# A change to a kernel

A Trainium2 kernel in raw Bass. Each change is traced through the code before it is run; then its result is given, and at the end why.

## The inputs

From the reference program:

~~~python
D_MODEL = 1024
BATCH = 1
SEQ = 512
DEPTH = 2
N_MIXERS = 2
N_SSD_LAYERS = (DEPTH + 1) // 2
N_HGRN_LAYERS = DEPTH // 2
SSD_EXPAND = 2
SSD_D_INNER = SSD_EXPAND * D_MODEL
SSD_HEAD_DIM = 64
SSD_N_HEADS = SSD_D_INNER // SSD_HEAD_DIM
SSD_N_GROUPS = 4
SSD_HEADS_PER_GROUP = SSD_N_HEADS // SSD_N_GROUPS
SSD_D_STATE = 128
SSD_CONV_WIDTH = 4
SSD_CHUNK = 128
SSD_BC_DIM = SSD_N_GROUPS * SSD_D_STATE
SSD_CONV_DIM = SSD_D_INNER + 2 * SSD_BC_DIM
SSD_IN_DIM = SSD_D_INNER + SSD_CONV_DIM + SSD_N_HEADS
HGRN_EXPAND = 128
HGRN_N_HEADS = D_MODEL // HGRN_EXPAND
HGRN_HEAD_V = D_MODEL // HGRN_N_HEADS
HGRN_CHUNK = 64
HGRN_IN_DIM = 4 * D_MODEL
D_FF = 4 * D_MODEL
PLE_DIM = 256
DEEPNORM_ALPHA = (2.0 * DEPTH) ** 0.25
DEEPNORM_BETA = (8.0 * DEPTH) ** -0.25
LN_EPS = 1e-5
RMS_EPS = 1e-5
DEPTH_2 = 1
N_MEM = 256
MIX_WIDTH = D_MODEL
MEM_HEADS = 4
MEM_WIDTH = MIX_WIDTH // 4
MEM_HEAD_DIM = MEM_WIDTH // MEM_HEADS
MAIN_WIDTH = MIX_WIDTH - MEM_WIDTH
MLA_HEADS = 12
def setup_inputs(seed=0):
    out = dict(first_inputs(seed))
    for name, value in second_inputs(seed + 1).items():
        if name != "x":
            out[name + "_2"] = value
    return out
def setup_inputs(seed=0):
    import zlib
    import numpy as np
    out = dict(_drawn_inputs(seed))
    spreads = {}
    factors = {'ssd_conv_b': 6.378,
     'ssd_d': 8.0,
     'ssd_norm_w': 8.0,
     'hgrn_norm_w': 8.0,
     'norm_g_l0_2': 8.0,
     'q_norm_g_l0_2': 8.0,
     'kv_norm_g_l0_2': 8.0,
     'mem_norm_g_l0_2': 8.0,
     'final_norm_g_2': 2.785}
    for name, (base, spread) in spreads.items():
        noise = np.random.default_rng([zlib.crc32(name.encode()), seed]).standard_normal(out[name].shape)
        drawn = base * np.exp(spread * noise) if base else spread * noise
        out[name] = __import__('jax').numpy.asarray(drawn.astype(out[name].dtype))
    for name, factor in factors.items():
        out[name] = (out[name] * factor).astype(out[name].dtype)
    return out
~~~

## The kernel

This version passes the check below. Parts that the changes do not touch are left out, as marked.

~~~python
from contextlib import ExitStack
import numpy as np
import concourse.bass as bass
from concourse import mybir
ALU = mybir.AluOpType
ACT = mybir.ActivationFunctionType
AX = mybir.AxisListType
F32 = mybir.dt.float32
I32 = mybir.dt.int32
F32R = mybir.dt.float32r
ds = bass.ds
P = 128
T = 512
NT = T // P
D = 1024
KD = D // P
HALF = 512
NHALF = D // HALF
# ... lines 19 to 34 left out
KS = S_IN // P
# ... lines 36 to 44 left out
QK = NOPE + ROPE
# ... lines 46 to 54 left out
A_CW, A_CB, A_ROWS = 0, TAPS * CONV_BLOCKS, (TAPS + 1) * CONV_BLOCKS
B_G, B_B, B_SN, B_NG, B_MG, B_QG, B_KG, B_HG = 0, 32, 64, 80, 88, 96, 99, 101
B_ROWS = 102
QUARTERS = 4
MLP_UNITS = ("up0", "up1", "down0", "down1")
# ... lines 60 to 78 left out
class Banks:
    def __init__(self):
        self.before = [0] * 8
        self.table = {}
    def stage(self, stage, uses, turns=1):
        per = [0] * 8
        for name, b in uses:
            self.table[stage, name] = (b, self.before[b] + per[b], b)
            per[b] += 1
        for name, b in uses:
            bank, first, _ = self.table[stage, name]
            self.table[stage, name] = (bank, first, per[bank])
        for b in range(8):
            self.before[b] += per[b] * turns
    def at(self, stage, name, i=0):
        bank, first, per = self.table[stage, name]
        return bank, first + i * per
def first_and_last(k, n):
    return {"start": k == 0, "stop": k == n - 1}
def build(nc, x, p, cst, par_a, par_b, w_ssd, w_dt, dt_bias, a_log, d_skip, w_ssd_out, w_hgrn, w_hgrn_out,
          ln_g, ln_b, w_mlp1, w_mlp2, w_gate, w_proj, mem, pos, w_mla, w_uq, w_ukv, w_mem, w_mla_out, fin_g, out):
    with ExitStack() as ctx:
# ... lines 101 to 106 left out
        rn = sb("rn", [P, NT, D])
# ... lines 108 to 120 left out
        psum = ctx.enter_context(nc.psum_tensor("psum", [P, 8, HALF], F32))
# ... lines 122 to 124 left out
        at = [0]
# ... lines 126 to 137 left out
        at[0] = 0
# ... lines 139 to 171 left out
        yT = [Mh[:].rearrange("p a b -> p (a b)")[:, 0:KS * P].rearrange("p (k l) -> p k l", k=KS),
# ... lines 173 to 175 left out
        def part(name, first, *shape):
            return nc.alloc_sbuf_tensor_at(name, [P, *shape], F32R, offset=arena_base + 4 * first)
        f_hi, f_lo = part("f_hi", 5632, KD, T), part("f_lo", 13824, KD, T)
# ... lines 179 to 182 left out
        at[0] = 0
# ... lines 184 to 190 left out
        at[0] = 9728
# ... lines 192 to 205 left out
        at[0] = 0
# ... lines 207 to 216 left out
        at[0] = at_pre
# ... lines 218 to 225 left out
        at[0] = max(at[0], at_post)
# ... lines 227 to 239 left out
        gate = rn
# ... lines 241 to 246 left out
        input_low = sem("input_low")
# ... lines 248 to 256 left out
        norm_ready = sem("norm_ready")
# ... lines 258 to 266 left out
        banks = Banks()
        banks.stage("start", [("par", 0), ("par_b", 1)] + [(("x", t, h), 2 + (2 * t + h) % 4) for t in range(NT) for h in range(2)]
                    + [(("p", i, k), 6 + k) for i in range(DEPTH) for k in range(KP)])
        banks.stage("dt", [("dt", 0), ("acs", 1), ("tot", 2), ("acsT", 3)])
        banks.stage("ssd", [("B", 0), ("C", 1), (("acs", 0), 4), (("acs", 1), 5), (("acs", 2), 6), (("acs", 3), 7),
                            (("x", 0), 2), (("acs", 4), 4), (("acs", 5), 5), (("acs", 6), 6), (("acs", 7), 7),
                            (("x", 1), 3), (("xt", 0), 4), (("x", 2), 0), ("CB", 2), ("BT", 3), (("xt", 1), 5),
                            (("x", 3), 1), (("xt", 2), 6), (("z", 0), 0), (("xt", 3), 7), (("z", 1), 1),
                            (("z", 2), 2), (("z", 3), 3), (("st", 0), 4), (("st", 1), 5), (("st", 2), 6),
                            (("yd", 0), 7), (("yd", 1), 4), (("yo", 1), 7), (("yd", 2), 5), (("yo", 2), 4),
                            (("yd", 3), 6), (("yo", 3), 5)], S_GROUPS)
        banks.stage("yT", [((t, g), 4 + g) for t in range(NT) for g in range(S_GROUPS)])
        def norm_banks(stage):
            banks.stage(stage, [((t, h), 4 + (2 * t + h) % 4) for t in range(NT) for h in range(2)])
        def out_banks(stage):
            banks.stage(stage, [(t, t) for t in range(NT)], NHALF)
        def mlp_banks(i):
            banks.stage(f"mlp{i}", [((kind, m), (4, 0)[u % 2] + m) for u, kind in enumerate(MLP_UNITS) for m in range(4)], QUARTERS)
            norm_banks(f"norm{i}1")
        def ple_banks(i):
            banks.stage(f"gate{i}", [((h, t), 4 * h + t) for h in range(NHALF) for t in range(NT)])
            banks.stage(f"proj{i}", [((h, t), 4 * h + t) for t in range(NT) for h in range(NHALF)])
        out_banks("ssd_out")
        norm_banks("norm00")
        mlp_banks(0)
        ple_banks(0)
        norm_banks("turn0")
        banks.stage("hgrn", [(n, b) for n, b in (("q", 0), ("f", 1), ("vg0", 2), ("vg1", 3))]
                    + [(("lev", n), 4 + n % 2) for n in range(LEVELS + 1)]
                    + [("kt", 6), (("st", 0), 7), (("st", 1), 6), (("st", 2), 7), ("o", 6), ("ot", 7)], H_HEADS)
        banks.stage("hgrn_out", [((h, t), (4, 0)[h] + t) for h in range(NHALF) for t in range(NT)])
        norm_banks("norm10")
        mlp_banks(1)
        ple_banks(1)
        banks.stage("memT", [((m, h), 2 * m + h) for m in range(MT) for h in range(2)])
        banks.stage("memkv", [(("k", c), c) for c in range(2)] + [(("v", m), 2 + m) for m in range(MT)])
        norm_banks("norm_mla")
        banks.stage("cq", [(t, t) for t in range(NT)])
        banks.stage("ckv", [(t, t) for t in range(NT)])
        banks.stage("lora", [(("q", t), 4 + t) for t in range(NT)] + [(("kv", t), 4 + t) for t in range(NT)])
        banks.stage("qm", [(c, c) for c in range(2)])
        banks.stage("mgate", [((h, t), t) for h in range(NHALF) for t in range(NT)])
        banks.stage("uq", [((n, t), t) for n in range(3) for t in range(NT)])
# ... lines 310 to 332 left out
        def slot_of(stage, n=0):
            return slots[(unit0[stage] + n) % 2]
        def as_k(s, cols=HALF):
            return s[:, 0:4096 // cols * cols].rearrange("p (k n) -> p k n", n=cols)
        LAND = 4 * 16
        def landed(pe, stage, n=0, i=0, per=0):
            u = unit0[stage] + n
            pe.wait_ge(units_landed[u % 2], LAND * (u // 2 + 1) + i * (LAND * (per // 2)))
        def wait_taken(eng, stage, name, i=0):
            b, n = banks.at(stage, name, i)
            eng.wait_ge(bank_free[b], n + 1)
        def wait_full(eng, stage, name, i=0):
# ... lines 345 to 347 left out
        def wait_filled_before(eng, stage, name, i=0):
# ... lines 349 to 355 left out
        def _(sp):
            def slot_free(stage, n=0, i=0, per=0):
                u = unit0[stage] + n
                if stage in in_parts and u - 2 in split_units:
                    sp.wait_ge(low_made, (split_units.index(u - 2) + 1) * KD + i * (per * KD))
                    sp.sem_inc(sig("slot_given"), 1)
                elif stage == "mlp0" and n == 1:
                    wait_full(sp, "ssd_out", NT - 1, NHALF - 1)
                elif stage == "hgrn_out" or stage == "hgrn" and per:
                    head = n if stage == "hgrn" else H_HEADS + n
                    sp.wait_ge(sig("cols_low"), 3 * (head - 1) + i * (3 * per))
                    sp.sem_inc(sig("slot_given"), 1)
                elif u >= 2:
                    sp.wait_ge(units_begun, u + i * per)
# ... lines 370 to 395 left out
            def load_group(g, first):
# ... lines 397 to 401 left out
                for c in range(4):
                    sp.dma_start(as_k(slots[0])[:, 2 * c:2 * c + 2, :],
                                 w3[:, 2 * c:2 * c + 2, ds(g * HALF + S_X, HALF)]).then_inc(units_landed[0], 16)
# ... lines 405 to 407 left out
                for c in range(4):
                    sp.dma_start(as_k(slots[1])[:, 2 * c:2 * c + 2, :],
                                 w3[:, 2 * c:2 * c + 2, ds(g * HALF + S_Z, HALF)]).then_inc(units_landed[1], 16)
# ... lines 411 to 416 left out
            def load_mlp(i):
                def up(j, n, q):
                    load((P, KD, HALF), rows_cols(w_mlp1[i], 0, (q + j) * (2 * HALF) + n * HALF, HALF), f"mlp{i}", 4 * j + n, q, 4)
                def down(h, q):
                    load((P, KD, HALF), rows_cols(w_mlp2[i], q * D, h * HALF, HALF), f"mlp{i}", 2 + h, q, 4)
# ... lines 422 to 441 left out
            def load_head(n, i, per):
                s, done = slot_free("hgrn", n, i, per)
                for c in range(4):
                    first = c * D + n * P + (i * (2 * P) if per else 0)
                    sp.dma_start(as_k(s)[:, :, c * P:(c + 1) * P],
                                 wh[:, :, ds(first, P) if per else slice(first, first + P)]).then_inc(done, 16)
# ... lines 448 to 479 left out
        def _(pe):
            def claim(stage, name, i=0):
                b, n = banks.at(stage, name, i)
                if not isinstance(n, int) or n > 0:
                    pe.wait_ge(bank_free[b], n)
                return b
            def turn(b, cols, src, kp=P, mp=P):
                return pe.transpose(psum[0:mp, b, cols:cols + kp], src, con[0:kp, C_ID:C_ID + kp])
            def turn_rows(stage, src, t, wait_sem, n):
                pe.wait_ge(wait_sem, n)
                for h in range(2):
                    b = claim(stage, (t, h))
                    for c in range(4):
                        m = turn(b, c * P, src[:, t, (4 * h + c) * P:(4 * h + c + 1) * P])
                    m.then_inc(bank_full[b], 1)
            norms = [0]
# ... lines 496 to 506 stand in the diff
                        wait_taken(pe, stage, name(t, h))
            pe.wait_ge(con_in, 16)
            for t in range(NT):
# ... lines 510 to 634 left out
            for t in range(NT):
                for g in range(S_GROUPS):
                    wait_taken(pe, "yT", (t, g))
            def times_out(stage, left, n_units_, h, static=False):
                for n in range(n_units_):
                    last = n == n_units_ - 1
                    landed(pe, stage, h * n_units_ + n)
                    w = as_k(slot_of(stage, h * n_units_ + n))
                    def tile(t, n=n, last=last, w=w):
                        b = t if n else claim(stage, t, h)
                        for k in range(KD):
                            m = pe.matmul(psum[:, b, :], left(n * KD + k, t), w[:, k, :],
                                          start=(n == 0 and k == 0), stop=(last and k == KD - 1))
                            if t == 0 and k == 0:
                                m.then_inc(units_begun, 1)
                        if last:
                            m.then_inc(bank_full[b], 1)
                    if last:
                        return tile
                    for t in range(NT):
                        tile(t)
            def out_and_norm(stage, norm, left, n_units_):
# ... lines 657 to 669 stand in the diff
                    if begins:
                        pe.wait_ge(low_made, first + (k + 1) + i * (per * KD))
                    if ready:
# ... lines 673 to 717 stand in the diff
                    for h in range(NHALF):
                        b = claim(f"proj{i}", (h, t))
                        for k in range(KP):
                            m = pe.matmul(psum[:, b, :], pT[:, i, k, t * P:(t + 1) * P], w[:, k, h * HALF:(h + 1) * HALF],
                                          **first_and_last(k, KP))
# ... lines 723 to 733 stand in the diff
                    pe.wait_ge(sig("cols_low"), h * 3 + (n + 1))
                def passes(out, hi_lo, k):
                    (still_hi, still_lo), (moving_hi, moving_lo) = hi_lo
                    for n_pass, (a, m_) in enumerate(((still_hi, moving_hi), (still_hi, moving_lo), (still_lo, moving_hi))):
                        m = pe.matmul(out, a, m_, start=k == 0 and n_pass == 0, stop=k == KD - 1 and n_pass == 2)
                        if n == 0 and k == 0 and n_pass == 0:
                            m.then_inc(units_begun, 1)
                    return m
                if n < 2:
                    b = claim("hgrn", "qf"[n], h)
                    cols = slice(n * P, (n + 1) * P)
                    for k in range(KD):
                        m = passes(psum[:, b, :], ((w_hi[:, k, cols], w_lo[:, k, cols]), (f_hi[:, k, :], f_lo[:, k, :])), k)
                    m.then_inc(bank_full[b], 1)
                else:
                    b = claim("hgrn", f"vg{n - 2}", h)
                    cols = slice(2 * P, 4 * P)
                    for tt in range(2):
                        tokens = slice((2 * (n - 2) + tt) * P, (2 * (n - 2) + tt + 1) * P)
# ... lines 753 to 827 left out
            hgrn_core(0, 0, first=True)
# ... lines 829 to 833 left out
            hgrn_core(1, 3, last=True)
            hgrn_turn(H_HEADS - 1)
            def hgrn_out(h, **results):
                times_parts("hgrn_out", h, lambda t, k: (o_hi[:, k, t * P:(t + 1) * P], o_lo[:, k, t * P:(t + 1) * P],
# ... lines 838 to 846 stand in the diff
                    b = claim("memT", (m_, h))
                    for c in range(4):
                        m = turn(b, c * P, mem_tok[:, m_, (4 * h + c) * P:(4 * h + c + 1) * P])
                    m.then_inc(bank_full[b], 1)
            for m_ in range(MT):
                for h in range(2):
                    wait_taken(pe, "memT", (m_, h))
# ... lines 854 to 862 left out
            for m_ in range(MT):
                b = claim("memkv", ("v", m_))
                for k in range(KD):
# ... lines 866 to 872 stand in the diff
                w = slot_of(unit, n)[:, 0:KD * cols].rearrange("p (k n) -> p k n", k=KD)
                for t in range(NT):
                    b = claim(stage, name(t))
                    for k in range(KD):
                        m = pe.matmul(psum[:, b, 0:cols], fT[:, k, t * P:(t + 1) * P], w[:, k, :], **first_and_last(k, KD))
# ... lines 878 to 927 left out
            def weigh(stage, name, i, nk, values, next_scores=None, turn_next=None, before=None):
                for t in range(NT + 1):
                    if t < NT:
                        if next_scores:
                            bs = claim(stage, name("next_s", t), i)
                        else:
                            wait_taken(pe, before, ("next_s", t))
# ... lines 935 to 981 left out
        def _(act):
# ... lines 983 to 1012 left out
            with act.Fori(0, S_GROUPS) as g:
# ... lines 1014 to 1018 left out
                def conv_start(n, name, blk):
                    act.drain()
                    b = full("ssd", name, g)
                    act.activation(cv[:, n % 3, :], psum[:, b, :], ACT.Identity, scale=col_a[:, ds(blk + (A_CW + 3 * CONV_BLOCKS), 1)],
                                   bias=col_a[:, ds(blk + A_CB, 1)]).then_inc(sig("conv_begun"), 1)
# ... lines 1024 to 1073 left out
            for t in range(NT):
                for g in (0, 2):
                    b = full("yT", (t, g))
                    for c in range(4):
                        k = 4 * g + c
                        m = act.mul(yT[t][:, k, :], psum[:, b, c * P:(c + 1) * P], col_b[:, B_SN + k:B_SN + k + 1])
                    m.then_inc(bank_free[b], 1)
            norms = [0]
            def split_high(stage, n=0, i=0, per=0, follows=True):
                landed(act, stage, n, i, per)
                u = part0[stage] + n
                for k in range(KD):
                    if follows:
                        act.wait_ge(blocks_begun, (u - 1) * KD + (k + 2) + i * (per * KD))
                    act.copy(w_hi[:, k, :], as_k(slot_of(stage, n))[:, k, :]).then_inc(high_made, 1)
            def input_parts(stage, t):
                for h in range(2):
# ... lines 1091 to 1103 stand in the diff
                            input_parts(stage, t - 1)
                    if t == 1 and meanwhile:
                        meanwhile()
            def mlp(i):
                stage = f"mlp{i}"
                def quarter(q, last=False):
                    for n in range(2):
                        done = KF * i + 4 * n
                        def relu(c):
                            if c == 3 or c == 0 and n == 1:
                                act.wait_ge(sig("hidden_low"), done + (1 if c else 0) + q * KD)
                            b = full(stage, (MLP_UNITS[n], c), q)
                            act.activation(sq[:, c % 3, :], psum[:, b, :], ACT.Relu).then_inc(bank_free[b], 1)
                        def high(c):
                            act.wait_ge(sig("squared"), done + (c + 1) + q * KD)
                            act.copy(hid_hi[:, 4 * n + c, :], sq[:, c % 3, :]).then_inc(sig("hidden_high"), 1)
                        for c in range(3):
                            relu(c)
                        high(0)
                        high(1)
                        relu(3)
                        high(2)
                        high(3)
                        split_high(stage, 2 + n, q, 4)
                    if not last:
                        for n in range(2):
                            split_high(stage, 4 + n, q, 4)
                split_high(stage, 1)
# ... lines 1132 to 1141 stand in the diff
                        act.activation(sg[:, t, h * HALF:(h + 1) * HALF], psum[:, b, :], ACT.Sigmoid).then_inc(bank_free[b], 1)
            norm("norm00", B_G, B_B, parts=True, meanwhile=lambda: split_high("mlp0", follows=False))
            mlp(0)
            ple(0)
            def split_cols_high(par, c):
                cols = slice(c * P, (c + 1 + (c == 2)) * P)
                act.copy(w_hi[:, :, cols], as_k(slot_of("hgrn", par))[:, :, cols]).then_inc(sig("cols_high"), 1)
            for t in range(NT):
                turned_out("turn0", t)
                input_parts("turn0", t)
# ... lines 1152 to 1156 left out
            def gates(par, h):
# ... lines 1158 to 1165 left out
                act.activation(f_t[:, 1, :], f_t[:, 0, :], ACT.Ln, bias=1.0).then_inc(sig("ln_ready"), 1)
# ... lines 1167 to 1174 left out
            def ends(par, h):
# ... lines 1176 to 1189 left out
            def out_root(h):
# ... lines 1191 to 1194 left out
                act.activation(hsq[:, 1, :], hsq[:, 0, :], ACT.Sqrt, scale=1.0 / P, bias=eps_h[:, 0:1]).then_inc(sig("oroot_ready"), 1)
# ... lines 1196 to 1231 left out
            hgrn_head(0, 0, first=True)
# ... lines 1233 to 1238 left out
            split_high("hgrn_out", follows=False)
            for k in range(H_HEADS):
                if k == H_HEADS - 1:
                    out_root(k)
                    out_turned(k)
# ... lines 1244 to 1251 stand in the diff
            act.activation(sinn, sinn, ACT.Sin)
            act.activation(cosn, cosn, ACT.Sin).then_inc(sig("trig_ready"), 1)
            for m_ in range(MT):
                act.wait_ge(sig("mem_ms"), m_ + 1)
                act.activation(ms[:, m_, 1:2], ms[:, m_, 0:1], ACT.Sqrt).then_inc(sig("mem_root"), 1)
            for m_ in range(MT):
                b = full("memT", (m_, 0))
                for c in range(4):
                    m = act.mul(memT[:, c, m_ * P:(m_ + 1) * P], psum[:, b, c * P:(c + 1) * P], col_b[:, B_MG + c:B_MG + c + 1])
# ... lines 1261 to 1264 left out
            for m_ in range(MT):
                b = full("memkv", ("v", m_))
                act.copy(v_mem[:, m_, :], psum[:, b, 0:MEM_W]).then_inc(bank_free[b], 1)
            norm("norm_mla", B_NG)
# ... lines 1269 to 1275 left out
            for h in range(NHALF):
                for t in range(NT):
                    b = full("mgate", (h, t))
                    act.activation(gate[:, t, h * HALF:(h + 1) * HALF], psum[:, b, :], ACT.Silu).then_inc(bank_free[b], 1)
# ... lines 1280 to 1288 left out
            def exp(nth, par, t, width, scale):
                act.wait_ge(sig("max_ready"), nth * NT + (t + 1))
                act.activation(prob[:, t % 2, 0:width], psum[:, t, 0:width], ACT.Exp, scale=scale,
                               bias=smx[:, par, 1, t:t + 1], accum_out=smx[:, par, 2, t:t + 1]).then_inc(bank_free[t], 1)
# ... lines 1293 to 1328 left out
        def _(dve):
# ... lines 1330 to 1358 left out
            dve.tensor_tensor(sp1, chunk_heads(b), heads_on_all(dbias), ALU.add).then_inc(bank_free[b], 1)
# ... lines 1360 to 1374 left out
            with dve.Fori(0, S_GROUPS) as g:
# ... lines 1376 to 1425 left out
                for c in range(NT - 1):
# ... lines 1427 to 1431 left out
                    if c:
                        dve.tensor_tensor(prev[:, c, :], prev[:, c, :], psum[:, b, :], ALU.add).then_inc(bank_free[b], 1)
# ... lines 1434 to 1437 left out
                for c in range(NT):
# ... lines 1439 to 1441 left out
                    dve.tensor_tensor(ybuf, psum[:, b, :], xr[:, c, :], ALU.add).then_inc(bank_free[b], 1)
# ... lines 1443 to 1451 left out
                    dve.tensor_tensor(ys[c][:, ds(g * HALF, HALF)], ybuf, zs[:, c, :], ALU.mult).then_inc(sig("y_gated"), 1)
# ... lines 1453 to 1486 left out
            def norm(t, src, dst, eps, centred, gain=None):
                n = NT * norms[0] + t + 1
                stats(src, t, eps, centred).then_inc(var_ready, 1)
                dve.wait_ge(root_ready, n)
                dve.reciprocal(ms[:, t, 2:3], ms[:, t, 1:2])
                dve.drain()
                if centred:
                    return dve.tensor_scalar(dst, src, mv[:, t, 0:1], ms[:, t, 2:3], ALU.subtract, ALU.mult)
                if gain is None:
                    return dve.tensor_scalar(dst, src, ms[:, t, 2:3], None, ALU.mult)
                return dve.scalar_tensor_tensor(dst, src, ms[:, t, 2:3], gain, ALU.mult, ALU.mult)
            inputs_split = [0]
            def split_low(stage, n=0, i=0, per=0):
                first = (part0[stage] + n) * KD
                for k in range(KD):
                    dve.wait_ge(high_made, first + (k + 1) + i * (per * KD))
                    dve.tensor_tensor(w_lo[:, k, :], as_k(slot_of(stage, n))[:, k, :], w_hi[:, k, :].bitcast(F32),
                                      ALU.subtract).then_inc(low_made, 1)
            def input_parts(t):
                dve.wait_ge(input_high, NT * inputs_split[0] + t + 1)
# ... lines 1507 to 1529 stand in the diff
                    dve.scalar_tensor_tensor(rn[:, t, cols], res[:, t, cols], ALPHA, psum[:, b, :], ALU.mult, ALU.add)\
# ... lines 1531 to 1537 stand in the diff
                    def low(c):
                        dve.wait_ge(sig("hidden_high"), (KF * i + 4 * n + c + 1) + q * KD)
                        dve.tensor_tensor(hid_lo[:, 4 * n + c, :], sq[:, c % 3, :], hid_hi[:, 4 * n + c, :].bitcast(F32),
                                          ALU.subtract).then_inc(sig("hidden_low"), 1)
                    for c in range(4):
                        if c == 3:
                            low(0)
                        wait_taken(dve, stage, (MLP_UNITS[n], c), q)
                        a = sq[:, c % 3, :]
                        dve.tensor_tensor(a, a, a, ALU.mult).then_inc(sig("squared"), 1)
                    for c in range(1, 4):
                        low(c)
                def add(t, h, q):
                    b = full(stage, (MLP_UNITS[2 + h], t), q)
                    cols = slice(h * HALF, (h + 1) * HALF)
                    dve.tensor_tensor(rn[:, t, cols], rn[:, t, cols], psum[:, b, :], ALU.add).then_inc(bank_free[b], 1)
                split_low(stage, 1)
                for t in range(NT):
                    dve.wait_ge(res_ready, NT * (2 * i) + t + 1)
                    dve.tensor_scalar(rn[:, t, :], res[:, t, :], ALPHA, None, ALU.mult)
                with dve.Fori(0, QUARTERS - 1) as q:
                    for n in range(2):
                        hidden(n, q)
                        split_low(stage, 2 + n, q, 4)
                    for h in range(NHALF):
                        dve.drain()
                        for t in range(NT):
                            add(t, h, q)
                        split_low(stage, 4 + h, q, 4)
                q = QUARTERS - 1
                for n in range(2):
                    hidden(n, q)
                    split_low(stage, 2 + n, q, 4)
# ... lines 1571 to 1580 stand in the diff
                        cols = slice(h * HALF, (h + 1) * HALF)
                        b = full(f"proj{i}", (h, t))
                        wait_taken(dve, f"gate{i}", (h, t))
                        dve.tensor_tensor(sg[:, t, cols], sg[:, t, cols], psum[:, b, :], ALU.mult).then_inc(bank_free[b], 1)
                    dve.drain()
                    dve.tensor_tensor(res[:, t, :], res[:, t, :], sg[:, t, :], ALU.add).then_inc(sig(f"ple_done{i}"), 1)
            mixer_and_norm("ssd_out", "norm00", B_G, B_B, lambda: split_low("mlp0"))
            mlp(0)
            ple(0)
            def split_cols_low(par, h, c):
                dve.wait_ge(sig("cols_high"), h * 3 + (c + 1))
                cols = slice(c * P, (c + 1 + (c == 2)) * P)
                dve.tensor_tensor(w_lo[:, :, cols], as_k(slot_of("hgrn", par))[:, :, cols], w_hi[:, :, cols].bitcast(F32),
# ... lines 1594 to 1653 left out
            def head_core(par, h, first=False, splits=True, last=False):
# ... lines 1655 to 1676 left out
                for c in range(NT - 1):
                    b = full("hgrn", ("st", c), h)
                    if c:
                        dve.scalar_tensor_tensor(state[:, c, :], state[:, c - 1, :], elast[:, c:c + 1], psum[:, b, 0:P],
                                                 ALU.mult, ALU.add).then_inc(bank_free[b], 1)
# ... lines 1682 to 1701 left out
            head_core(0, 0, first=True)
# ... lines 1703 to 1708 left out
            head_out(1, 7)
            split_low("hgrn_out")
            for k in range(H_HEADS):
# ... lines 1712 to 1719 stand in the diff
            dve.tensor_copy(posf, posi[:].bitcast(I32))
            dve.drain()
            freq = con[:, C_FREQ:C_FREQ + HR].unsqueeze(1).broadcast_to([P, NT, HR])
            dve.tensor_tensor(ang, posf.unsqueeze(2).broadcast_to([P, NT, HR]), freq, ALU.mult)
            dve.drain()
            for dst, quarter in ((sinn, 0.0), (cosn, 0.25)):
                dve.tensor_scalar(turns, ang, 1.0 / TWO_PI, quarter, ALU.mult, ALU.add)
                dve.drain()
                dve.tensor_scalar(turns, turns, MAGIC, None, ALU.add)
                dve.drain()
                dve.tensor_scalar(turns, turns, -MAGIC, None, ALU.add)
                dve.drain()
                dve.scalar_tensor_tensor(dst, turns, -PI_A, ang, ALU.mult, ALU.add)
                dve.drain()
                dve.scalar_tensor_tensor(dst, turns, -PI_B, dst, ALU.mult, ALU.add)
                dve.drain()
                dve.scalar_tensor_tensor(dst, turns, -PI_C, dst, ALU.mult, ALU.add)
# ... lines 1737 to 1744 left out
            for m_ in range(MT):
                stats(mem_tok[:, m_, :], m_, EPS, False).then_inc(sig("mem_ms"), 1)
                dve.wait_ge(sig("mem_root"), m_ + 1)
# ... lines 1748 to 1757 left out
            for t in range(NT):
                norm(t, res[:, t, :], rn[:, t, :], EPS, False).then_inc(norm_ready, 1)
# ... lines 1760 to 1773 left out
            for name, s, width, dst in (("cq", 0, Q_LORA, cq_n), ("ckv", 1, KV_LORA, ckv_n)):
                for t in range(NT):
# ... lines 1776 to 1783 left out
                    dve.tensor_scalar(r[:, 8:9], r[:, 7:8], EPS, None, ALU.add).then_inc(sig(f"{name}_ms"), 1)
# ... lines 1785 to 1860 left out
            for h in range(NHALF):
                for t in range(NT):
                    b = full("mla_out", t, h)
                    cols = slice(h * HALF, (h + 1) * HALF)
                    dve.tensor_tensor(rn[:, t, cols], res[:, t, cols], psum[:, b, :], ALU.add).then_inc(bank_free[b], 1)
                    if h == 1:
                        dve.drain()
                        norm(t, rn[:, t, :], res[:, t, :], EPS, False, gb[:, 0, :]).then_inc(sig("out_ready"), 1)
        @block.gpsimd
        def _(pool):
# ... lines 1871 to 1885 left out
            def residual(n):
                pool.wait_ge(gb_in, 32 * (n + 1))
                for t in range(NT):
                    pool.wait_ge(norm_ready, NT * n + t + 1)
                    pool.tensor_tensor(res[:, t, :], rn[:, t, :], gb[:, 0, :], ALU.mult).then_inc(sig("res_scaled"), 1)
                    pool.wait_ge(sig("res_scaled"), NT * n + t + 1)
                    pool.tensor_tensor(res[:, t, :], res[:, t, :], gb[:, 1, :], ALU.add).then_inc(res_ready, 1)
# ... lines 1893 to 1918 left out
            def head_rows(par, h):
                cols = slice(h * QK, (h + 1) * QK) if isinstance(h, int) else ds(h * QK, QK)
                pool.tensor_copy(hq[:, par, :, :], q_tok[:, :, cols]).then_inc(sig("hq_copied"), 1)
                pool.tensor_copy(hk[:, par, :, :], k_tok[:, :, cols]).then_inc(sig("head_rows"), 1)
# ... lines 1923 to 1972 left out
~~~

## The check

Each version is built for the chip and then run in the instruction-level simulator with its race detector on. The run must end, and the outputs must be finite and agree with the reference within bounds. A version can fail by a data race, a semaphore race, a deadlock, NaN or inf, wrong values, a read of memory that it has not written, or a refusal by the build. The simulator fills memory that was never written with NaN and refuses most reads of bytes that still belong to an earlier tile.

## Change 1, to the kernel above

~~~diff
--- before.py
+++ after.py
@@ -496,11 +496,12 @@
             def norm_turns(stage, after):
                 n = norms[0]
                 norms[0] += 1
-                for t in range(NT + 1):
-                    if t < NT and after is not None:
+                for t in range(NT):
+                    if after is not None:
                         after(t)
                     if t > 0:
                         turn_rows(stage, rn, t - 1, norm_ready, NT * n + t)
+                return lambda: turn_rows(stage, rn, NT - 1, norm_ready, NT * (n + 1))
             def wait_features(stage, name=lambda t, h: (t, h)):
                 for t in range(NT):
                     for h in range(2):
@@ -657,13 +658,15 @@
                 tile = times_out(stage, left, n_units_, 0)
                 for t in range(NT):
                     tile(t)
-                norm_turns(norm, times_out(stage, left, n_units_, 1))
-            out_and_norm("ssd_out", "norm00", lambda k, t: yT[t][:, k, :], 2)
+                return norm_turns(norm, times_out(stage, left, n_units_, 1))
+            last_turn = out_and_norm("ssd_out", "norm00", lambda k, t: yT[t][:, k, :], 2)
             inputs_split = [0]
-            def wait_input_parts():
+            def next_input():
+                before = NT * inputs_split[0]
                 inputs_split[0] += 1
-                pe.wait_ge(input_low, NT * inputs_split[0])
-            def times_parts(stage, n, operands, use, i=0, per=0, cs=range(4), begins=True, ends=True, ready=None):
+                return lambda n: pe.wait_ge(input_low, before + n)
+            def times_parts(stage, n, operands, use, i=0, per=0, cs=range(4), begins=True, ends=True, ready=None,
+                            cols=None):
                 first = (part0[stage] + n) * KD
                 bank = {}
                 for k in range(KD):
@@ -673,45 +676,56 @@
                         ready(k)
                     for c in cs:
                         if k == 0:
-                            bank[c] = claim(*use(c))
+                            bank[c] = claim(*use(c)) if cols is None or begins else banks.at(*use(c))[0]
                         still_hi, still_lo, moving_hi, moving_lo = operands(c, k)
                         for n_pass, (a, m_) in enumerate(((still_hi, moving_hi), (still_hi, moving_lo), (still_lo, moving_hi))):
-                            m = pe.matmul(psum[:, bank[c], :], a, m_, start=k == 0 and n_pass == 0,
+                            m = pe.matmul(psum[:, bank[c], cols or slice(0, HALF)], a, m_, start=k == 0 and n_pass == 0,
                                           stop=k == KD - 1 and n_pass == 2)
                             if c == cs[0] and n_pass == 0 and (begins if k == 0 else ends):
                                 m.then_inc(blocks_begun, 1)
                             if c == cs[0] and n_pass == 1 and k == 0 and begins:
                                 m.then_inc(units_begun, 1)
-                        if k == KD - 1:
+                        if k == KD - 1 and (cols is None or ends):
                             m.then_inc(bank_full[bank[c]], 1)
-            def mlp(i):
+            def mlp(i, last_turn):
                 stage = f"mlp{i}"
-                wait_input_parts()
-                def up(n, q):
+                input_ready = next_input()
+                def up(n, q, cols=None, **part):
+                    tokens = cols or slice(0, T)
                     times_parts(stage, n, lambda c, k: (w_hi[:, k, c * P:(c + 1) * P], w_lo[:, k, c * P:(c + 1) * P],
-                                                        f_hi[:, k, :], f_lo[:, k, :]),
-                                lambda c: (stage, (MLP_UNITS[n], c), q), q, 4)
+                                                        f_hi[:, k, tokens], f_lo[:, k, tokens]),
+                                lambda c: (stage, (MLP_UNITS[n], c), q), q, 4, cols=cols, **part)
                 def down(h, q, **results):
                     times_parts(stage, 2 + h, lambda t, k: (hid_hi[:, k, t * P:(t + 1) * P], hid_lo[:, k, t * P:(t + 1) * P],
                                                             w_hi[:, k, :], w_lo[:, k, :]),
                                 lambda t: (stage, (MLP_UNITS[2 + h], t), q), q, 4,
                                 ready=None if h else lambda k: pe.wait_ge(sig("hidden_low"), (KF * i + k + 1) + q * KD), **results)
+                input_ready(2)
+                up(0, 0, slice(0, T // 2), ends=False)
+                last_turn()
+                input_ready(NT)
+                up(0, 0, slice(T // 2, T), begins=False)
                 with pe.Fori(0, QUARTERS - 1) as q:
-                    for n in range(2):
-                        up(n, q)
+                    up(1, q)
                     for h in range(NHALF):
                         down(h, q)
+                    up(0, q + 1)
                 q = QUARTERS - 1
-                for n in range(2):
-                    up(n, q)
+                up(1, q)
                 down(0, q)
-                norm_turns(f"norm{i}1", lambda t: down(1, q, cs=(t,), begins=t == 0, ends=t == NT - 1))
-            def ple(i):
-                wait_input_parts()
-                for h in range(NHALF):
+                return norm_turns(f"norm{i}1", lambda t: down(1, q, cs=(t,), begins=t == 0, ends=t == NT - 1))
+            def ple(i, last_turn):
+                input_ready = next_input()
+                def gate_results(h, **results):
                     times_parts(f"gate{i}", h, lambda t, k: (f_hi[:, k, t * P:(t + 1) * P], f_lo[:, k, t * P:(t + 1) * P],
                                                              w_hi[:, k, :], w_lo[:, k, :]),
-                                lambda t, h=h: (f"gate{i}", (h, t)))
+                                lambda t: (f"gate{i}", (h, t)), **results)
+                for t in range(NT):
+                    input_ready(t + 1)
+                    gate_results(0, cs=(t,), begins=t == 0, ends=t == NT - 1)
+                    if t == 0:
+                        last_turn()
+                gate_results(1)
                 landed(pe, f"proj{i}")
                 w = slot_of(f"proj{i}")[:, 0:KP * D].rearrange("p (k n) -> p k n", k=KP)
                 for t in range(NT):
@@ -723,11 +737,10 @@
                             if t == 0 and h == 0 and k == 0:
                                 m.then_inc(units_begun, 1)
                         m.then_inc(bank_full[b], 1)
-            mlp(0)
-            ple(0)
+            ple(0, mlp(0, last_turn))
             for t in range(NT):
                 turn_rows("turn0", res, t, sig("ple_done0"), t + 1)
-            wait_input_parts()
+            next_input()(NT)
             def hgrn_project(par, i, n):
                 h = 2 * i + par
                 if n < 3:
@@ -838,9 +851,8 @@
                                                          w_hi[:, k, :], w_lo[:, k, :]),
                             lambda t: ("hgrn_out", (h, t)), ready=None if h else lambda k: pe.wait_ge(sig("o_low"), k + 1), **results)
             hgrn_out(0)
-            norm_turns("norm10", lambda t: hgrn_out(1, cs=(t,), begins=t == 0, ends=t == NT - 1))
-            mlp(1)
-            ple(1)
+            last_turn = norm_turns("norm10", lambda t: hgrn_out(1, cs=(t,), begins=t == 0, ends=t == NT - 1))
+            ple(1, mlp(1, last_turn))
             for m_ in range(MT):
                 pe.wait_ge(sig("mem_normed"), m_ + 1)
                 for h in range(2):
@@ -866,7 +878,7 @@
                     m = pe.matmul(psum[:, b, 0:MEM_W], memT[:, k, m_ * P:(m_ + 1) * P], w[:, k, MEM_W:2 * MEM_W],
                                   **first_and_last(k, KD))
                 m.then_inc(bank_full[b], 1)
-            norm_turns("norm_mla", None)
+            norm_turns("norm_mla", None)()
             wait_features("norm_mla")
             def by_tokens(stage, unit, cols, n=0, name=lambda t: t):
                 landed(pe, unit, n)
@@ -1091,13 +1103,15 @@
                     wait_taken(act, stage, (t, h))
                 tokens = slice(t * P, (t + 1) * P)
                 act.copy(f_hi[:, :, tokens], fT[:, :, tokens]).then_inc(input_high, 1)
-            def norm(stage=None, gain=None, bias=None, parts=False, meanwhile=None):
+            def norm(stage=None, gain=None, bias=None, parts=False, meanwhile=None, before_last=None):
                 n = norms[0]
                 norms[0] += 1
                 for t in range(NT + 1):
                     if t < NT:
                         act.wait_ge(var_ready, NT * n + t + 1)
                         act.activation(ms[:, t, 1:2], ms[:, t, 0:1], ACT.Sqrt).then_inc(root_ready, 1)
+                    if t == NT and before_last:
+                        before_last()
                     if t > 0 and stage:
                         turned_out(stage, t - 1, gain, bias)
                         if parts:
@@ -1132,10 +1146,9 @@
                 with act.Fori(0, QUARTERS - 1) as q:
                     quarter(q)
                 quarter(QUARTERS - 1, last=True)
-                norm(f"norm{i}1", B_G + 16 * i + 8, B_B + 16 * i + 8, parts=True)
+                norm(f"norm{i}1", B_G + 16 * i + 8, B_B + 16 * i + 8, parts=True, before_last=lambda: split_high(f"gate{i}"))
             def ple(i):
-                for h in range(NHALF):
-                    split_high(f"gate{i}", h)
+                split_high(f"gate{i}", 1)
                 for h in range(NHALF):
                     for t in range(NT):
                         b = full(f"gate{i}", (h, t))
@@ -1244,8 +1257,7 @@
                 wait_taken(act, "hgrn", "ot", k)
                 act.copy(o_hi[:, k, :], oT[:, k, :]).then_inc(sig("o_high"), 1)
             split_high("hgrn_out", 1)
-            norm("norm10", B_G + 16, B_B + 16, parts=True)
-            split_high("mlp1")
+            norm("norm10", B_G + 16, B_B + 16, parts=True, before_last=lambda: split_high("mlp1"))
             mlp(1)
             ple(1)
             act.wait_ge(sig("angles_ready"), 1)
@@ -1507,23 +1519,26 @@
                 tokens = slice(t * P, (t + 1) * P)
                 dve.tensor_tensor(f_lo[:, :, tokens], fT[:, :, tokens], f_hi[:, :, tokens].bitcast(F32),
                                   ALU.subtract).then_inc(input_low, 1)
-            def add_and_norm(norm_stage, gain, bias, add, meanwhile=None):
-                for t in range(NT):
+            def add_and_norm(norm_stage, gain, bias, add, meanwhile=None, before_last=None):
+                for t in range(NT):
+                    if t > 1:
+                        input_parts(t - 2)
                     add(t)
                     dve.drain()
                     norm(t, rn[:, t, :], rn[:, t, :], LN_EPS, True).then_inc(norm_ready, 1)
-                    if t > 1:
-                        input_parts(t - 2)
                     if t:
                         turned_out(norm_stage, t - 1, gain, bias)
                     if t == 1 and meanwhile:
                         meanwhile()
+                if before_last:
+                    before_last()
+                input_parts(NT - 2)
                 turned_out(norm_stage, NT - 1, gain, bias)
-                input_parts(NT - 2)
                 input_parts(NT - 1)
                 norms[0] += 1
                 inputs_split[0] += 1
-            def mixer_and_norm(out_stage, norm_stage, gain, bias, meanwhile=None, name=lambda h, t: (t, h)):
+            def mixer_and_norm(out_stage, norm_stage, gain, bias, meanwhile=None, name=lambda h, t: (t, h),
+                               before_last=None):
                 def add(t, h=1):
                     b = full(out_stage, *name(h, t))
                     cols = slice(h * HALF, (h + 1) * HALF)
@@ -1531,7 +1546,7 @@
                         .then_inc(bank_free[b], 1)
                 for t in range(NT):
                     add(t, 0)
-                add_and_norm(norm_stage, gain, bias, add, meanwhile)
+                add_and_norm(norm_stage, gain, bias, add, meanwhile, before_last)
             def mlp(i):
                 stage = f"mlp{i}"
                 def hidden(n, q):
@@ -1571,10 +1586,10 @@
                 dve.drain()
                 for t in range(NT):
                     add(t, 0, q)
-                add_and_norm(f"norm{i}1", B_G + 16 * i + 8, B_B + 16 * i + 8, lambda t: add(t, 1, q))
+                add_and_norm(f"norm{i}1", B_G + 16 * i + 8, B_B + 16 * i + 8, lambda t: add(t, 1, q),
+                             before_last=lambda: split_low(f"gate{i}"))
             def ple(i):
-                for h in range(NHALF):
-                    split_low(f"gate{i}", h)
+                split_low(f"gate{i}", 1)
                 dve.wait_ge(res_ready, NT * (2 * i + 2))
                 for t in range(NT):
                     for h in range(NHALF):
@@ -1712,8 +1727,8 @@
                 dve.wait_ge(sig("o_high"), k + 1)
                 dve.tensor_tensor(o_lo[:, k, :], oT[:, k, :], o_hi[:, k, :].bitcast(F32), ALU.subtract).then_inc(sig("o_low"), 1)
             split_low("hgrn_out", 1)
-            mixer_and_norm("hgrn_out", "norm10", B_G + 16, B_B + 16, name=lambda h, t: ((h, t), 0))
-            split_low("mlp1")
+            mixer_and_norm("hgrn_out", "norm10", B_G + 16, B_B + 16, name=lambda h, t: ((h, t), 0),
+                           before_last=lambda: split_low("mlp1"))
             mlp(1)
             ple(1)
             dve.wait_ge(sig("pos_in"), 16)
~~~

### Trace

1. The hunks in order.
- `norm_turns`: the loop shrinks to `range(NT)`. The turn of tile 3 is returned as a closure (`norm_ready`, norm banks).
- `out_and_norm` returns that closure. `wait_input_parts` becomes `next_input`, a wait on a chosen count of `input_low`. `times_parts` gains `cols` (a column slice of a bank; claim and `bank_full` increment become conditional).
- `mlp` on PE: `up(0, 0)` is split into token halves around `last_turn()`, and `up(0, q + 1)` moves to the end of each trip.
- `ple` on PE: gate half 0 goes token by token, with `last_turn()` after tile 0.
- Call sites: `ple(0, mlp(0, last_turn))`, `next_input()(NT)`, the `norm10` closure, and `norm_turns("norm_mla", None)()`.
- ACT: `before_last` in `norm`; `split_high(gate, 0)` and `split_high("mlp1")` move ahead of the last turned tile.
- DVE: `input_parts(t - 2)` moves before `add`; `before_last` and the matching `split_low` moves.
- No hunk touches `banks.stage`, `norm_banks` or `mlp_banks`.

2. What the shortened loop issues. For t = 0..3, `after(t)` runs, then for t > 0 `turn_rows(stage, rn, t - 1, norm_ready, NT * n + t)`. So tiles 0, 1, 2 are turned with waits 4n+1, 4n+2, 4n+3. The closure turns tile 3 with `NT * (n + 1)`, the same threshold as the removed t = 4 trip. `n` is a local of each call, so late evaluation is sound. For `norm_mla` the closure is called at once, and `wait_features` follows it. That call site is equivalent to the old one.

3. Which banks the turns use: `norm_banks` gives `4 + (2 * t + h) % 4`. Tile 0 has banks 4, 5; tile 1 has 6, 7; tile 2 has 4, 5; tile 3 has 6, 7. The deferred turn therefore needs banks 6 and 7.

4. Which banks the first `up` uses: `mlp_banks` gives `(4, 0)[u % 2] + m` with u = 0 for `up0`, that is banks 4, 5, 6, 7. Question: can `up(0, 0, slice(0, T // 2), ends=False)` claim banks 6 and 7 before tile 3 has been turned? The call leaves `begins` at its default True, so `claim(*use(c)) if cols is None or begins` takes the claim branch for c = 0..3.

5. Count for bank 6, from `Banks.stage`.
- "start": `("p", i, k)` is `6 + k`, so k = 0 for two values of i gives 2.
- "dt" uses banks 0 to 3: none.
- "ssd": `("acs", 2)`, `("acs", 6)`, `("xt", 2)`, `("st", 2)`, `("yd", 3)` make 5, times S_GROUPS = 4, so 20. Running total 22.
- "yT": `4 + g` with g = 2, four tiles, so 4. Running total 26.
- "ssd_out" uses banks 0 to 3: none.
- "norm00": tile 1 half 0 gets number 26, tile 3 half 0 gets 27. Running total 28.
- "mlp0": `("up0", 2)` gets first = 28.
`claim` does `pe.wait_ge(bank_free[b], n)` with n = 28 at q = 0. Each completed use frees its bank once, as `wait_taken` (`n + 1`) expects. Without tile 3 the count stops at 27.

6. Does PE really reach that claim? The order in `mlp` is `input_ready(2)`, `up(...)`, `last_turn()`. `before` is 0 for the first `next_input`, so the wait is `input_low >= 2`. DVE issues `input_parts(0)` at t = 2 and `input_parts(1)` at t = 3, both before any need for tile 3. ACT's `norm` covers tile 1's parts on its t = 2 trip, so `input_high` reaches 2. The wait on `input_low` closes.
In `times_parts`, k = 0: c = 0 claims bank 4 and c = 1 bank 5, last used by norm tile 2. That tile was turned inside `norm_turns`, and ACT and DVE handle it on their t = 3 trips. Those claims pass and matmuls go to banks 4 and 5. Then c = 2 claims bank 6 and waits for 28.

7. Who could supply the 28th free? Only the readers of `("norm00", (3, 0))`. On DVE, `turned_out(norm_stage, NT - 1, gain, bias)` comes after the loop; on ACT it is the t = 4 trip. The body of `turned_out` and the split of halves between the engines are left out, but either reader needs the transposed data, announced by `m.then_inc(bank_full[b], 1)` in `turn_rows`. That instruction sits in `last_turn()`, behind the blocked claim on PE's own stream. PE cannot pass its wait to issue it. The cycle is: PE waits for bank 6 to be freed, the reader waits for bank 6 to be full, and the filling instruction stands behind the PE wait. It closes on every schedule.

8. Might the unprinted lines 310 to 332 rewrite the table? The old order turned tile 3 inside `norm_turns` before any `up`, consistent with the printed count of 28. A different bank choice would have to come from lines not shown, and no printed line suggests it.

9. `mlp(1)` repeats the pattern: `norm10` tile 3 has banks 6 and 7, and `mlp1` up0 also claims 4 to 7. It is never reached.

10. The `ple` reorder, for comparison. Gate half 0 has banks `4 * 0 + t`, 0 to 3, previously used by `down1`. `last_turn()` for `norm01` needs 6 and 7, previously used by `down0` and by norm tile 1. These sets are disjoint, so gate tile 0 may precede the turn; its claim needs only DVE's `add(0, 1, q)`, made before. This place closes.

11. Column halves in one bank: the second half's `start` at k = 0 clears the written-bits of the whole bank. The PSUM page of the Trainium skill says bits are cleared and data kept, and the first half has already finished all its k, so nothing adds to it later. With `begins=False` the second half takes the bank from `banks.at` and adds no claim; `bank_full` is raised once, by the half with `ends`. The sums would be right if they ran.

12. `blocks_begun` over the halves: k = 0 increments in the first half (`begins`), k = 1..7 in the second (`ends`). That makes eight per unit, as before, and `units_begun` rises once.

13. Weighing: the claim of bank 6 for `up0` is met early, after the first normalisation, and blocks on every schedule before any later place can matter. The waits and increments involved are ordinary semaphore counts, so the build need not object; the simulator would then find PE, ACT and DVE stopped. The forecast is a deadlock.

Verdict before the run: it deadlocks (chance of passing: 4 in 100).

### Result

The version deadlocked.

~~~text
DeadlockException: Deadlock detected!
simulate(): machine quiescent with 64 timeline(s) still parked — deadlock:
  core 0 I-12286: parked on SemWait { wait: SyncWait { sync_type: semaphore, id: 134, ant_name: Some("norm_ready"), wait_mode: sem_ge_imm, wait_value: Some(5), wait_reg: None }, receive_overhead_ns: 35 }
  core 0 I-1370: parked on SemWait { wait: SyncWait { sync_type: semaphore, id: 122, ant_name: Some("bank_free6"), wait_mode: sem_ge_imm, wait_value: Some(28), wait_reg: None }, receive_overhead_ns: 29 }
[cut]
~~~

## Trying a fix

Steps 5 to 7 found it: `bank_free6` parked at 28 is `up0`'s claim of bank 6, placed before `last_turn()`. `norm_ready` at 5 belongs to the second normalisation, a consequence. The rest is cut. The deferred tile needs banks outside 4 to 7, also for `norm10`.

~~~diff
--- before.py
+++ after.py
@@ -278,5 +278,5 @@
         banks.stage("yT", [((t, g), 4 + g) for t in range(NT) for g in range(S_GROUPS)])
         def norm_banks(stage):
-            banks.stage(stage, [((t, h), 4 + (2 * t + h) % 4) for t in range(NT) for h in range(2)])
+            banks.stage(stage, [((t, h), 2 + h if t == NT - 1 else 4 + (2 * t + h) % 4) for t in range(NT) for h in range(2)])
         def out_banks(stage):
             banks.stage(stage, [(t, t) for t in range(NT)], NHALF)
~~~

Tile 3 now turns in banks 2 and 3, whose earlier uses in `ssd_out`, `hgrn_out` and `down1` are freed by `add` before the deferred turn. `up0` needs only norm tiles 0 to 2; gate tile 0 takes bank 0, so it still may precede the turn. `Banks` recounts every later use. The remaining risk is a left-out line that assumes the old banks, or a race in the new order that the deadlock hid. A pass is more likely than not. Chance of passing: 77 in 100.

The patched version passed the check.

The pass bears out that the deferred turn's banks were the fault, and the patch cures it, though the patched version was not run on a chip. The split `up0` and the late turn both stay. Of `up0`, only the bank claims and the first token half go without tile 3; the second half waits for it in `input_ready(NT)`, behind `last_turn()`. The line also moves tile 3 for `norm01`, `norm11`, `turn0`, `norm_mla` and `branchT`, which did not need it; in `norm_mla` its turn now follows the release of banks 2 and 3 by `memkv`. `norm10` needs no further mend.

## Why change 1 failed

The rule comes from the code: a queue must not wait for a bank whose release depends on an instruction behind that wait.

Before the change, `norm_turns` issued all four turns before `up`, so sharing banks 4 to 7 between the two was safe.

A chip would hang too, as the cycle is made of plain semaphore waits; the debugging page of the Trainium skill lists unsatisfiable waits as a cause of hangs.

The trace in hindsight. The forecast of a deadlock was right. Step 7 decided it, on step 5's count. Step 7 rested on the unprinted body of `turned_out`, and step 8 on unprinted lines 310 to 332; the parked wait settles both for bank 6. Step 9's second cycle at `mlp1` was not reached in the failing run; the patched version's banks remove it as well. Step 10's disjoint sets hold for the banks before the patch. In the patched version the deferred turn shares banks 2 and 3 with gate tiles 2 and 3, which PE issues after it, while gate tile 0 keeps bank 0 to itself. The column halves of steps 11 and 12 are untouched by the patch and passed in the simulator.

To carry over. When a queue's instruction is deferred behind later work, list the banks it fills and the counts that follow from it, and check that no wait now in front of it needs that instruction to have run, directly or through another engine.
